# A change to a kernel

A Trainium2 kernel in raw Bass. Each change is traced through the code before it is run; then its result is given, and at the end why.

## The inputs

From the reference program:

~~~python
D_MODEL = 1024
BATCH = 1
SEQ = 512
DEPTH = 2
DEC_BATCH = 8
DEC_SEQ = 8
PAST_LEN = 2048
PAGE_SIZE = 128
N_MIXERS = 2
N_ATTN_LAYERS = (DEPTH + 1) // 2
N_GLA_LAYERS = DEPTH // 2
EPS = 1e-6
WINDOW = 128
HEAD_DIM = 64
N_HEADS = D_MODEL // HEAD_DIM
N_KV_HEADS = 4
GROUP = N_HEADS // N_KV_HEADS
Q_DIM = N_HEADS * HEAD_DIM
KV_DIM = N_KV_HEADS * HEAD_DIM
GLA_HEADS = 4
GLA_DK = D_MODEL // 2
GLA_DV = D_MODEL
GLA_DK_HEAD = GLA_DK // GLA_HEADS
GLA_DV_HEAD = GLA_DV // GLA_HEADS
GLA_GATE_RANK = 16
GLA_GATE_NORMALIZER = 16.0
GLA_CHUNK = 64
GLA_IN_DIM = 2 * GLA_DK + 2 * GLA_DV + GLA_GATE_RANK
D_FF = -(-(8 * D_MODEL) // (3 * 256)) * 256
kernel_name = 'swa_gla_hybrid_decode_step'
_drawn_inputs = setup_inputs
def setup_inputs(seed: int = 0) -> dict:
    key = jax.random.key(seed)
    ks = jax.random.split(key, 18)
    f32 = jnp.float32
    nrm = lambda k, shape, scale: jax.random.normal(k, shape, f32) * scale
    return {
        'x_prompt': nrm(ks[0], (BATCH, SEQ, D_MODEL), 1.0),
        'x_sample': nrm(ks[1], (DEC_BATCH, DEC_SEQ, D_MODEL), 1.0),
        'cache_k': nrm(ks[2], (N_ATTN_LAYERS, DEC_BATCH, WINDOW, N_KV_HEADS, HEAD_DIM), 1.0),
        'cache_v': nrm(ks[3], (N_ATTN_LAYERS, DEC_BATCH, WINDOW, N_KV_HEADS, HEAD_DIM), 1.0),
        'state_gla': nrm(ks[4], (N_GLA_LAYERS, DEC_BATCH, GLA_HEADS, GLA_DK_HEAD, GLA_DV_HEAD), 1.0),
        'norm_mix': 1.0 + nrm(ks[5], (DEPTH, D_MODEL), 0.05),
        'norm_ffn': 1.0 + nrm(ks[6], (DEPTH, D_MODEL), 0.05),
        'norm_final': 1.0 + nrm(ks[7], (D_MODEL,), 0.05),
        'w_attn_in': nrm(ks[8], (N_ATTN_LAYERS, D_MODEL, Q_DIM + 2 * KV_DIM), D_MODEL ** -0.5),
        'w_attn_out': nrm(ks[9], (N_ATTN_LAYERS, Q_DIM, D_MODEL), Q_DIM ** -0.5),
        'attn_sinks': nrm(ks[10], (N_ATTN_LAYERS, N_HEADS), 0.5),
        'w_gla_in': nrm(ks[11], (N_GLA_LAYERS, D_MODEL, GLA_IN_DIM), D_MODEL ** -0.5),
        'w_gla_gate_up': nrm(ks[12], (N_GLA_LAYERS, GLA_GATE_RANK, GLA_DK), GLA_GATE_RANK ** -0.5),
        'b_gla_gate': nrm(ks[13], (N_GLA_LAYERS, GLA_DK), 0.1),
        'gla_out_norm': 1.0 + nrm(ks[14], (N_GLA_LAYERS, GLA_DV_HEAD), 0.05),
        'w_gla_out': nrm(ks[15], (N_GLA_LAYERS, GLA_DV, D_MODEL), GLA_DV ** -0.5),
        'w_ffn_in': nrm(ks[16], (DEPTH, D_MODEL, 2 * D_FF), D_MODEL ** -0.5),
        'w_ffn_out': nrm(ks[17], (DEPTH, D_FF, D_MODEL), D_FF ** -0.5),
    }
def setup_inputs(seed=0):
    import zlib
    import numpy as np
    out = dict(_drawn_inputs(seed))
    spreads = {}
    factors = {}
    for name, (base, spread) in spreads.items():
        noise = np.random.default_rng([zlib.crc32(name.encode()), seed]).standard_normal(out[name].shape)
        drawn = base * np.exp(spread * noise) if base else spread * noise
        out[name] = __import__('jax').numpy.asarray(drawn.astype(out[name].dtype))
    for name, factor in factors.items():
        out[name] = (out[name] * factor).astype(out[name].dtype)
    return out
~~~

## The kernel

This version passes the check below. Parts that the changes do not touch are left out, as marked.

~~~python
from contextlib import ExitStack
import numpy as np
import concourse.bass as bass
from concourse import mybir
F32 = mybir.dt.float32
FR = mybir.dt.float32r
BF16 = mybir.dt.bfloat16
U8 = mybir.dt.uint8
WIDTH = {F32: 4, FR: 4, BF16: 2, U8: 1}
ALU = mybir.AluOpType
ACT = mybir.ActivationFunctionType
P = 128
D = 1024
KC = D // P
NP_TOK = 512
NB, NT = 8, 8
NS_TOK = NB * NT
N = NP_TOK + NS_TOK
H = N // 2
# ... lines 20 to 23 left out
NKV, GRP = 4, 4
# ... lines 25 to 38 left out
NBLK = 189
# ... lines 40 to 42 left out
VG_BANK = (4, 5, 6, 7, 3)
HI_PARTS = [(3, EARLY, True), (O_HALF, B_F2[0] + 24, False),
            (B_F2[0] + 24, B_F1[1] + 2, True), (B_F1[1] + 2, NBLK - 1, False)]
LATER = O_HALF - EARLY
STAGE = 4
PIECE = 256
WARM = 5
RING = 2
# ... lines 51 to 59 left out
        for ph, (f0, f1) in enumerate(PHASES):
# ... lines 61 to 69 left out
ORDER, IN_AT, DOWN_AT = block_order()
# ... lines 71 to 79 left out
COUNT = {n: i + 1 for i, n in enumerate(WHOLE)}
NOT_OWN = [n for n0, n1, own in HI_PARTS if not own for n in range(n0, n1) if n in COUNT] + [NBLK - 1]
# ... lines 82 to 106 left out
        self.sem = sem
# ... lines 108 to 116 left out
class Chain:
    def __init__(self, eng, sem):
        self.eng, self.sem, self.n = eng, sem, 0
    def link(self, ins):
        self.n += 1
        ins.then_inc(self.sem, 1)
        self.eng.wait_ge(self.sem, self.n)
# ... lines 124 to 127 left out
STEPS = attention_steps()
# ... lines 129 to 131 left out
ENDING = [d for d, step in enumerate(STEPS) if step[0] == "s" or step[2] == 1]
O_HALF_A, O_ALL = ENDING.index(STEPS.index(("s", 1))) + 1, len(ENDING)
def o_use(d):
    return min(j for j, last in enumerate(ENDING) if last >= d)
def attention_fills():
# ... lines 137 to 139 left out
    for (kind, m), (early, late) in room.items():
        parts = [(early, i) for i in ((0, 0, 2, 2) if early < 0 else (0, 0, 1, 2))]
        parts += [(late, i) for i in (0, 0, 1, 2)]
        for c, at in enumerate(parts):
# ... lines 144 to 147 left out
    for at, unit in zip(parts, units):
        out.setdefault(at, []).append(unit)
    return out
FILLS = attention_fills()
Q_DONE = {unit[1]: at for (at, _), units in FILLS.items() for unit in units if unit[0] == "q" and unit[2] == KC - 1}
O_DONE = {unit[1]: at for at, units in FILLS.items() for unit in units if unit[0] == "o" and unit[2] == 1}
# ... lines 154 to 160 stand in the diff
    for h in range(GH):
        out += head_blocks(h)
    return out
def head_blocks(h):
# ... lines 165 to 195 left out
def raw(ap):
    return ap.bitcast(F32)
def build(nc, io):
    with ExitStack() as es:
        def sem(name):
            return es.enter_context(nc.semaphore(name))
        arena = es.enter_context(nc.sbuf_tensor("arena", [P, 212800], U8))
        here = [16512]
        def at(name, off, shape, dt=F32):
            return nc.alloc_sbuf_tensor_at(name, shape, dt, offset=off)
# ... lines 206 to 215 left out
        wst = sb("wst", [P, STAGE, 1024])
        x_at.append(here[0])
        whi = sb("whi", [P, RING, 1024], FR)
        x_at.append(here[0])
        wlo = sb("wlo", [P, RING, 1024], FR)
        acc = sb("acc", [P, N])
        rbc = sb("rbc", [P, N])
# ... lines 223 to 225 left out
        mean1 = sb("mean1", [P, P])
        gains = sb("gains", [P, 5, KC])
        rcol = sb("rcol", [P, 8])
        scol = sb("scol", [P, 8])
        epsz = sb("epsz", [P, 2])
        epsc, zero = epsz[:, 0:1], epsz[:, 1:2]
# ... lines 232 to 245 left out
        hhi = at("hhi", hhi_at, [P, FC, N], FR)
        hlo = at("hlo", hlo_at, [P, FC, N], FR)
        tail = take(12480)
        assert here[0] <= 229312, here[0]
# ... lines 250 to 256 stand in the diff
        bhi = at("bhi", r1 + 18432, [P, 3, 4, H], FR)
        thi = at("thi", r2, [P, 4, 4, H], FR)
        t32 = at("t32", r2 + 18432, [P, 3, 4, H])
        tlo = at("tlo", r2 + 18432, [P, 3, 4, H], FR)
# ... lines 261 to 272 left out
        htraw = {i: at(f"h{i}raw", ht_at[j][1], q4) for i, j in (("T1", "T2"), ("T2", "T4"), ("T3", "T3"), ("T4", "T4"))}
        more_hi = at("more_hi", hlo_at + 9216, [P, 3, 512], FR)
        more_at = (hlo_at + 15360, tail + 8064, tail + 10112)
        more_lo = [at(f"more_lo{i}", off, [P, 512], FR) for i, off in enumerate(more_at)]
        more_sum = [at(f"more_sum{i}", off, [P, 512]) for i, off in enumerate(more_at[:2])]
        ring_sum = at("ring_sum", x_at[2], [P, RING, 1024])
# ... lines 279 to 283 left out
        bias = at("bias", r2, [P, 16, 256])
# ... lines 285 to 303 left out
        S = at("S", r2 + 11776, [P, NCH, DV])
# ... lines 305 to 320 left out
        ps = es.enter_context(nc.psum_tensor("ps", [P, 8, 512], F32))
# ... lines 322 to 330 left out
        arrived = [sem(f"weights_arrived{i}") for i in range(STAGE)]
        zeroed = sem("zero_written")
        hi_split = sem("weights_hi_split")
        act_split = sem("weights_hi_split_by_scalar")
# ... lines 335 to 337 left out
        x_new, sq_done, hi_done = sem("x_updated"), sem("squares_done"), sem("x_hi_done")
# ... lines 339 to 358 left out
        h_hi, h_lo = [sem("h_hi0"), sem("h_hi1")], [sem("h_lo0"), sem("h_lo1")]
        b_hi, b_lo = sem("hidden_B11_hi"), sem("hidden_B11_lo")
        d_add = [sem("down_added0"), sem("down_added1")]
        y_done, s_y = sem("y_done"), sem("y_stored")
# ... lines 363 to 369 stand in the diff
        pt_done, pt_read, pv_done = sem("probs_turned"), sem("probs_turned_copied"), sem("pv_done")
        o_hi, o_lo = sem("attn_o_hi"), sem("attn_o_lo")
        unit_done, unit_read = sem("out_unit_done"), sem("out_unit_read")
        even_done = sem("out_even_tile_done")
        silr_done, gates_ready = sem("silu_r_done"), sem("gates_ready")
        sums_spread, samples_spread = sem("sample_squares_spread"), sem("samples_spread")
        s_s0in, s_s0out, s_sp = sem("sample_states_loaded"), sem("sample_states_stored"), sem("prompt_state_stored")
        gp = Tally(sem("gla_tensor"), gla_tensor_events())
        gv = Tally(sem("gla_vector"), gla_vector_events())
# ... lines 379 to 385 stand in the diff
            if n == B_O1 + 2:
                return o1hi[:, :], o1lo[:, :]
            return whi[:, n % RING, :], wlo[:, n % RING, :]
        def used(n):
            return w_used, COUNT[n]
        def added(l, ph, m):
            return (x_new if ph == 2 else d_add[l]), x_updates(l, ph, m)
        def quarter(q, l):
            if q in ("S1", "S2", "A22"):
                i = ("S1", "S2", "A22").index(q)
                return more_hi[:, i, :], more_lo[i][:, :], more_sum[i][:, :] if i < 2 else None
            r = (B_F1[l] + (q in ("S3", "S4"))) % RING
            c = slice(512, 1024) if q in ("A12", "S4") else slice(0, 512)
            return whi[:, r, c], wlo[:, r, c], ring_sum[:, r, c]
# ... lines 400 to 410 left out
        def ring_free(eng, n):
            for l in range(2):
                for ph, u in zip(DOWN_OF, LAST):
                    if n in DOWN_AT[l][ph][0:2]:
                        return eng.wait_ge(product_done[7 if n == DOWN_AT[l][ph][1] else 2], ordinal(l, u))
            eng.wait_ge(*used(n - RING))
# ... lines 417 to 445 left out
        def _(sp):
            w = io["w_blocks"]
            def piece(i):
                c = slice(PIECE * i, PIECE * (i + 1))
                sp.dma_start(wst[:, 0, c], w[0][:, c]).then_inc(s_w0[i] if i < 3 else arrived[0], 16)
            def chunk(c):
                sp.dma_start(x[:, c, :], io["x"][:, c, :]).then_inc(s_x[c], 16)
# ... lines 453 to 459 left out
            sp.dma_start(wst[:, 1, :], w[1]).then_inc(arrived[1], 16)
            chunk(6)
            sp.dma_start(wst[:, 2, :], w[2]).then_inc(arrived[2], 16)
# ... lines 463 to 465 left out
            for name, t in consts:
                sp.dma_start(t[tuple(slice(None) for _ in t.shape)], io[name]).then_inc(s_const, 16)
            sp.dma_start(wst[:, 3, :], w[3]).then_inc(arrived[3], 16)
            sp.dma_start(bias[:, :, :], io["bias"]).then_inc(s_bias, 16)
            for n, (dst, name) in ((STAGE, (ktx[:, :, :, 0:WIN], "ktx")), (STAGE + 1, (Vc[:, :, :], "vc"))):
                sp.wait_ge(*split_of(n - STAGE))
                sp.dma_start(wst[:, n % STAGE, :], w[n]).then_inc(arrived[n % STAGE], 16)
                sp.dma_start(dst, io[name]).then_inc(s_ctx, 16)
            for b in range(4):
                r = slice(32 * b, 32 * b + 32)
                r0 = 64 * (b % 2)
                sp.dma_start(bm[r, :, :], io["bm"][r0:r0 + 32, b // 2::2, :]).then_inc(s_rows, 16)
                for gg in range(2):
                    h = slice(2 * gg, 2 * gg + 2)
                    sp.dma_start(sbias[r, h, :], io["sbias"][32 * gg:32 * gg + 32]).then_inc(s_rows, 16)
                    sp.dma_start(sinks[r, h], io["sinks"][32 * gg:32 * gg + 32]).then_inc(s_rows, 16)
            for n in range(STAGE + 2, O_HALF + STAGE):
                sp.wait_ge(*split_of(n - STAGE))
                if n < B_O0:
                    sp.dma_start(wst[:, n % STAGE, :], w[n]).then_inc(arrived[n % STAGE], 16)
                else:
                    m, c0 = B_O0 + (2 * n - 2 * B_O0) % KC, 512 * (n // O_HALF)
                    sp.dma_start(wst[:, n % STAGE, :].rearrange("p (t c) -> p t c", t=2),
                                 w[m:m + 2, :, c0:c0 + 512].rearrange("t p c -> p t c")
                                 ).then_inc(arrived[n % STAGE], 16)
            def stage_free(n):
                if n in COUNT:
                    sp.wait_ge(*split_of(n))
# ... lines 494 to 496 left out
                sp.wait_ge(summed["S3"], ordinal(l, u))
                if by_transfer(q, u):
                    sp.wait_ge(q_neg[q], transfers(q, l, u))
                else:
                    sp.wait_ge(*low_of(q, l, u))
# ... lines 502 to 513 stand in the diff
            def split(n):
                slot, own = n % STAGE, n in OWN
                if own:
                    pool.wait_ge(arrived[slot], 16 * (n // STAGE + 1))
                    pool.wait_ge(*used(B_O1 - 1 if n == B_O1 + 2 else n - RING))
                    nc.gpsimd.tensor_tensor(ring(n)[0], wst[:, slot, :], zero[:, :].broadcast_to([P, 1024]),
                                            ALU.add).then_inc(hi_split, 1)
                    pool.wait_ge(hi_split, OWN.index(n) + 1)
                else:
                    pool.wait_ge(act_split, NOT_OWN.index(n) + 1)
                hi, lo = ring(n)
                nc.gpsimd.tensor_tensor(lo, wst[:, slot, :], raw(hi), ALU.subtract).then_inc(w_split, 1)
            def quarter_low(q, l, u):
                hi, lo, _ = quarter(q, l)
                n = blocks_of(l, u)[q == "A22"]
                c = slice(0, 512) if q == "A11" else slice(512, 1024)
                if by_transfer(q, u):
                    pool.wait_ge(q_neg[q], transfers(q, l, u))
                    pool.dma_start(lo, io["w_blocks"][ORDER[n]][:, c], accum_op=ALU.add).then_inc(q_moved[q], 16)
                else:
                    pool.wait_ge(q_hi[q], ordinal(l, u))
                    nc.gpsimd.tensor_tensor(lo, wst[:, n % STAGE, c], raw(hi), ALU.subtract).then_inc(q_lo[q], 1)
            def ffn(l):
                for n in range(B_F1[l], IN_AT[l][N_DIRECT]):
                    split(n)
                for ph, us in zip(DOWN_OF, SERIES):
                    quarter_low("A11", l, us[0])
                    quarter_low("A12", l, us[0])
                    for u, nxt in zip(us, us[1:]):
                        quarter_low("A11", l, nxt)
# ... lines 544 to 550 stand in the diff
            for n in list(range(3, EARLY)) + list(range(O_HALF, B_F1[0])):
                split(n)
            ffn(0)
# ... lines 554 to 559 stand in the diff
            def three(out, stat, mov, start, stop, skip=False):
                mm(out, stat[0], mov[0], start=start, stop=False, skip_group_check=skip)
                mm(out, stat[0], mov[1], start=False, stop=False, skip_group_check=skip)
                return mm(out, stat[1], mov[0], start=False, stop=stop, skip_group_check=skip)
            def feature_block(b, n, src, c0, nch, first, last, fresh=None, part=None):
                lo, hi = part or (0, nch)
                w_hi, w_lo = ring(n)
                for c in range(lo, hi):
# ... lines 568 to 570 left out
                    for a in range(2):
                        s = slice(a * H, (a + 1) * H)
                        ins = three(ps[:, b + a, 0:H], (w_hi[:, w], w_lo[:, w]),
                                    (src[0][:, c0 + c, s], src[1][:, c0 + c, s]),
# ... lines 575 to 577 left out
            def tile(n, b, src, before=None):
# ... lines 579 to 581 left out
                feature_block(b, n, src, 0, KC, True, True).then_inc(w_used, 1)
# ... lines 583 to 662 left out
            def scores(d):
                if STEPS[d][0] == "p":
                    _, n, j = STEPS[d]
# ... lines 666 to 705 left out
            def values(d):
# ... lines 707 to 711 left out
                if STEPS[d][0] == "p":
                    _, n, j = STEPS[d]
# ... lines 714 to 798 left out
            def ffn(l):
# ... lines 800 to 856 left out
                def down(ph, m, c0, c1):
                    f0, f1 = PHASES[ph]
                    n = DOWN_AT[l][ph][m]
                    if c0 == 0:
                        pe.wait_ge(*split_of(n))
                        if m >= 2:
                            pe.wait_ge(*added(l, ph, m - 2))
# ... lines 864 to 867 left out
                    for c in range(c0, c1):
# ... lines 869 to 871 left out
                        for a in range(2):
                            s = slice(a * H, (a + 1) * H)
                            hi, lo = hidden_tile(f0 + c)
                            ins = three(ps[:, 2 * (m % 2) + a, 0:H], (whi[:, n % RING, w], wlo[:, n % RING, w]),
# ... lines 876 to 878 left out
                for ph, us in zip(DOWN_OF, SERIES):
# ... lines 880 to 883 left out
                    n_in = PHASES[ph][1] - PHASES[ph][0]
                    down(ph, 0, 0, 2)
                    left_up(before)
                    down(ph, 0, 2, n_in)
                    for m in range(1, KC - 2 if l and ph else KC):
                        down(ph, m, 0, n_in)
# ... lines 890 to 902 stand in the diff
                for i, src in enumerate((gs, sq)):
                    pe.wait_ge(sq_last, 2 * a + i + 1)
                    ins = token_sums(a, src, (False, True)[i])
                ins.then_inc(tok_sums, 1)
# ... lines 907 to 913 stand in the diff
                            pe.wait_ge(*split_of(n))
                            pe.wait_ge(*added(1, 2, m - 2))
# ... lines 916 to 932 stand in the diff
            def gate_pre(h):
                if h == 0:
                    pe.wait_ge(gates_ready, 1)
                else:
                    pe.wait_ge(gv.sem, gv["v", h - 2] if h > 1 else gv["z", 0])
                b = 4 if h else 1
                for a in range(2):
                    ins = mm(ps[:, b + a, 0:H], wz[0:96, h, :], gds[0:96, a * H:(a + 1) * H], start=True, stop=True)
# ... lines 941 to 949 left out
            def scores_and_keys(h):
# ... lines 951 to 955 left out
                for t in range(NQB):
                    ts = slice(t * P, (t + 1) * P)
                    ins = mm(ps[:, 6, ts], k1[:, ts], q1[:, ts], start=True, stop=True)
                ins.then_inc(gp.sem, gp.one("at", h))
                mm(packed(ps[:, 7, 0:P]), k1s[:, :], q1[:, NP_TOK:N], start=True, stop=True).then_inc(gp.sem, gp.one("ats", h))
# ... lines 961 to 1075 left out
        def _(dve):
            chain = Chain(dve, v_chain)
            tt, ts, stt = nc.vector.tensor_tensor, nc.vector.tensor_scalar, nc.vector.scalar_tensor_tensor
# ... lines 1079 to 1115 left out
            def read_values(part, last_block, dst, c0, width, two=False):
                dve.wait_ge(*used(last_block))
                for t in range(TT):
                    m = P if part else min(P, N - t * P)
                    src = ps[0:m, 3 + t // 2, t % 2 * width:(t % 2 + 1) * width] if two else ps[0:m, VG_BANK[t], 0:width]
# ... lines 1121 to 1180 left out
            def biased(d):
# ... lines 1182 to 1185 left out
                if STEPS[d][0] == "p":
                    _, n, j = STEPS[d]
# ... lines 1188 to 1234 left out
            def sample_views(t, bank):
                gg, bh = divmod(t, 2)
                src = ps[:, bank, 0:P].rearrange("p (b j k) -> p j b k", b=4, j=GRP)
# ... lines 1238 to 1285 left out
            def ffn(l):
# ... lines 1287 to 1291 left out
                def up(f):
                    dve.wait_ge(*used(IN_AT[l][f] + 1))
                    dve.wait_ge(silu_done[l], TILES.index(f) + 1)
                    chain.link(tt(gs[:, :], gs[:, :], rbc[:, :], ALU.mult))
                    tt(halves(h32), pair(2), halves(gs), ALU.mult).then_inc(u_read[l], 1)
                def hidden_low(f):
                    dve.wait_ge(h_hi[l], whole_tiles(f))
                    hi, lo = hidden_tile(f)
                    tt(lo, flat_of(f), raw(hi), ALU.subtract).then_inc(h_lo[l], 1)
                def half_low(f):
                    j = f % 4
                    dve.wait_ge(b_hi, turn_of(l, f))
                    tt(h1lo[:, j, :], h32[:, 0:H], raw(h1hi[:, j, :]), ALU.subtract).then_inc(b_lo, 1)
                def hidden_sum(op, f):
# ... lines 1306 to 1319 left out
                    tt(out, a, b, ALU.subtract).then_inc(ht_sum[op], 1)
                def sum_of_hidden_low(op, f):
# ... lines 1322 to 1325 left out
                    tt(htlo[op][:, j, :], htraw[op][:, j, :], raw(hthi[op][:, j, :]), ALU.subtract).then_inc(ht_lo[op], 1)
# ... lines 1327 to 1338 left out
                def token_sum(op, a, b):
                    _, _, out = operand(op)
                    tt(out, a, b, ALU.subtract).then_inc(t_summed, 1)
                def operand_low(op):
                    hi, lo, flat = operand(op)
                    dve.wait_ge(op_hi, 7 * l + HIGHS.index(op) + 1)
                    tt(lo, flat, raw(hi), ALU.subtract).then_inc(op_lo[op], 1)
# ... lines 1346 to 1356 left out
                def sum_s1(u):
                    n = blocks_of(l, u)[1]
                    dve.wait_ge(arrived[n % STAGE], 16 * (n // STAGE + 1))
                    weight_sum("S1", u, stage(u, "21"), stage(u, "22"), ALU.add)
                def sum_s2(u):
                    n = blocks_of(l, u)[0]
                    dve.wait_ge(arrived[n % STAGE], 16 * (n // STAGE + 1))
# ... lines 1364 to 1368 left out
                def last_a22_low(u):
                    hi, lo, _ = quarter("A22", l)
                    dve.wait_ge(q_hi["A22"], ordinal(l, u))
                    tt(lo, stage(u, "22"), raw(hi), ALU.subtract).then_inc(q_lo["A22"], 1)
                def sum_low(q, u):
# ... lines 1374 to 1378 left out
                    tt(lo, flat, raw(hi), ALU.subtract).then_inc(q_lo[q], 1)
                def bank_of(u):
                    return 4 + ordinal(l, u) % 2
                def left_hidden(u):
# ... lines 1383 to 1385 left out
                    dve.wait_ge(silu_done[l], TILES.index(f) + 1)
                    tt(h32[:, 0:H], ps[:, bank_of(u), 0:H], gs[:, 0:H], ALU.mult).then_inc(seven_read, 1)
                def left_x(u):
                    dve.wait_ge(product_done[4], ordinal(l, u))
                    xm = x[:, 2 * u[2] + 1, 0:H]
                    tt(xm, ps[:, bank_of(u), 0:H], xm, ALU.add).then_inc(seven_read, 1)
                def top(u):
                    o = ordinal(l, u)
                    if u[0] == "in":
# ... lines 1395 to 1400 left out
                        tt(gs[:, 0:H], ps[:, 6, 0:H], kept[:, 0, :], ALU.add).then_inc(top_read, 1)
                        dve.wait_ge(product_done[3], o)
                        dve.wait_ge(copied[6], o)
                        tt(gs[:, H:N], ps[:, 7, 0:H], kept[:, 2, :], ALU.add).then_inc(top_read, 1)
# ... lines 1405 to 1412 left out
                    tt(xl, ps[:, 6, 0:H], xl, ALU.add).then_inc(top_read, 1)
                    dve.wait_ge(product_done[3], o)
                    tt(xr, ps[:, 7, 0:H], xr, ALU.add).then_inc(top_read, 1)
                def corner(u):
                    o = ordinal(l, u)
                    dve.wait_ge(copied[5], o)
                    if u[0] == "in":
# ... lines 1420 to 1422 left out
                        tt(h32[:, H:N], ps[:, bank_of(u), 0:H], kept[:, 1, :], ALU.add).then_inc(corner_read, 1)
                        return
                    xr = x[:, 2 * u[2] + 1, H:N]
                    chain.link(tt(xr, xr, kept[:, 1, :], ALU.add))
                    dve.wait_ge(product_done[7], o)
                    tt(xr, ps[:, bank_of(u), 0:H], xr, ALU.add).then_inc(corner_read, 1)
                def right_hidden(u):
                    f = u[1]
                    dve.wait_ge(silu_done[l], TILES.index(f) + 1)
                    dve.wait_ge(corner_read, ordinal(l, u))
                    out = htraw["T3"][:, f % 4, :] if in_halves(u) and first_half(f) else h32[:, H:N]
                    ins = tt(out, h32[:, H:N], gs[:, H:N], ALU.mult)
# ... lines 1435 to 1437 left out
                        hidden_sum("T2", f)
                        hidden_sum("T3", f)
                def down(ph, m):
                    dve.wait_ge(*used(DOWN_AT[l][ph][m]))
# ... lines 1442 to 1447 stand in the diff
                gate(0)
                normed_x(0, 4)
                up(0)
                normed_x(4, KC)
# ... lines 1452 to 1568 left out
            tt(gd[0:RANK, :].rearrange("p (a n) -> p a n", a=2), ps[0:RANK, 0:2, 0:H],
               rbc[0:RANK, :].rearrange("p (a n) -> p a n", a=2),
               ALU.mult).then_inc(tile_read.sem, tile_read.one("gate", 0))
# ... lines 1572 to 1575 left out
            tt(gds[32:32 + RANK, :], gd[0:RANK, :], raw(gds[0:RANK, :]), ALU.subtract).then_inc(gates_ready, 1)
# ... lines 1577 to 1614 left out
            def products(h):
                dve.wait_ge(tile_read.sem, tile_read["k", h])
                dve.wait_ge(ga.sem, ga["e1", h])
                tt(q1[:, :], q1[:, :], QK[:, 2 * h, :], ALU.mult).then_inc(gv.sem, gv.one("q1", h))
# ... lines 1619 to 1622 left out
            def carried(h):
                dve.wait_ge(ga.sem, ga["e3", h])
                tt(q2[:, :], q2[:, :], QK[:, 2 * h, :], ALU.mult).then_inc(gv.sem, gv.one("q2", h))
# ... lines 1626 to 1658 left out
                dve.wait_ge(gp.sem, gp["at", h])
# ... lines 1660 to 1745 left out
            for m in range(KC):
                dve.wait_ge(*used(B_O1 + m))
                add_projection(3, m)
                if m == 2:
# ... lines 1750 to 1785 stand in the diff
                scaled(1, m)
        @block.scalar
        def _(act):
            chain = Chain(act, a_chain)
            fn = nc.scalar.activation
            def chunk(t, m):
                return t[:, m, :] if isinstance(m, int) else t[:, bass.ds(m, 1), :]
            def gain(k, m):
                return gains[:, k, m:m + 1] if isinstance(m, int) else gains[:, k, bass.ds(m, 1)]
            def prepare(k, m, first=False):
                if k:
                    act.wait_ge(x_new, m + (KC * (k - 1) + 1))
                if k < 4:
                    fn(chunk(xhi, m), chunk(x, m), ACT.Copy, scale=gain(k, m)).then_inc(hi_done, 1)
                if k or not first:
                    act.wait_ge(acc_done, m + KC * k)
                fn(sq[:, :] if isinstance(m, int) else sq[:, :].unsqueeze(1), chunk(x, m),
                   ACT.Square).then_inc(sq_done, 1)
            def rms(k, b, columns):
                act.wait_ge(norm_mm, k + 1)
                ins = fn(halves(std), pair(b), ACT.Sqrt, bias=epsc[:, :])
                if columns:
                    fn(scol[:, 0:NQB], ps[:, 2, 0:2 * NQB].rearrange("p (t e) -> p t e", e=2)[:, :, 0], ACT.Sqrt,
                       bias=epsc[:, :])
                    m = P if k == 2 else NS_TOK
                    ins = fn(scol[0:m, NQB:TT], ps[0:m, 2, 2 * NQB:2 * NQB + 1], ACT.Sqrt, bias=epsc[0:m, :])
                ins.then_inc(std_done, 1)
            def early(n):
                act.wait_ge(arrived[n % STAGE], 16 * (n // STAGE + 1))
                act.wait_ge(w_used, n - (RING - 1))
                fn(whi[:, n % RING, :], wst[:, n % STAGE, :], ACT.Copy).then_inc(early_hi, 1)
            act.dma_start(gains[:, :, :], io["gains"]).then_inc(s_gain, 16)
            for c in range(1, KC, 2):
                act.dma_start(x[:, c, :], io["x"][:, c, :]).then_inc(s_x[c], 16)
            act.wait_ge(zeroed, 1)
            fn(scol[:, 7:8], zero[:, :], ACT.Copy)
            def high(m):
                act.wait_ge(s_x[m], 16)
                fn(xhi[:, m, :], x[:, m, :], ACT.Copy, scale=gains[:, 0, m:m + 1]).then_inc(hi_done, 1)
            def squares(m):
                if m:
                    act.wait_ge(acc_done, m)
                fn(sq[:, :], x[:, m, :], ACT.Square).then_inc(sq_done, 1)
            for m in range(4):
                act.wait_ge(s_w0[m] if m < 3 else arrived[0], 16)
                c = slice(PIECE * m, PIECE * (m + 1))
                fn(whi[:, 0, c], wst[:, 0, c], ACT.Copy).then_inc(first_hi, 1)
# ... lines 1833 to 1838 left out
            fn(whi[:, 1, :], wst[:, 1, :], ACT.Copy).then_inc(first_hi, 1)
            for m in range(4, KC):
                high(m)
                squares(m - 1)
                if m == KC - 2:
                    act.wait_ge(arrived[2], 16)
                    act.wait_ge(w_used, 1)
                    fn(whi[:, 0, :], wst[:, 2, :], ACT.Copy).then_inc(first_hi, 1)
# ... lines 1847 to 1850 left out
            fn(bias[:, :, :], bias[:, :, :], ACT.Copy, scale=-1.0).then_inc(bias_turned, 1)
            act.dma_start(io["k_kept"], io["k_cache"][:, NT:WIN, :]).then_inc(s_out, 16)
            act.dma_start(io["v_kept"], io["v_cache"][:, NT:WIN, :]).then_inc(s_out, 16)
# ... lines 1854 to 1856 left out
            fn(sbias[:, :, :], sbias[:, :, :], ACT.Copy, scale=-1.0).then_inc(bias_turned, 1)
            act.wait_ge(tile_read.sem, tile_read["K", 1])
            act.dma_start(io["k_new"], KT[:, :, NP_TOK - WIN:N]).then_inc(s_out, 16)
            act.dma_start(io["v_new"][0:P, :], V[:, NQB - 1, :]).then_inc(s_out, 16)
            act.dma_start(io["v_new"][P:P + NS_TOK, :], V[0:NS_TOK, NQB, :]).then_inc(s_out, 16)
# ... lines 1862 to 1883 left out
            def o_high(d):
# ... lines 1885 to 1887 left out
                if STEPS[d][0] == "p":
                    n = STEPS[d][1]
                    fn(hhi[:, n, 0:NP_TOK], ps[:, bank, :], ACT.Copy).then_inc(o_hi, 1)
                else:
                    gg, bh = divmod(STEPS[d][1], 2)
                    src = ps[:, bank, 0:P].rearrange("p (b j k) -> p j b k", b=4, j=GRP)
                    tok = slice(NP_TOK + 32 * bh, NP_TOK + 32 * bh + 32)
                    fn(hhi[:, GRP * gg:GRP * (gg + 1), tok].rearrange("p j (b k) -> p j b k", b=4), src,
                       ACT.Copy).then_inc(o_hi, 1)
            def late_split(n):
                act.wait_ge(arrived[n % STAGE], 16 * (n // STAGE + 1))
                ring_free(act, n)
                fn(whi[:, n % RING, :], wst[:, n % STAGE, :], ACT.Copy).then_inc(act_split, 1)
# ... lines 1901 to 1921 left out
            def ffn(l):
# ... lines 1923 to 1943 left out
                def operand_high(op):
                    hi, _, flat = operand(op)
# ... lines 1946 to 2048 left out
            for dst, name in ((q1[:, 0:NQB * P], "cm"), (q2[:, :], "scanm")):
                act.dma_start(dst, io[name]).then_inc(s_glac, 16)
            for j in range(4):
                r, q = slice(32 * j, 32 * j + SPREAD), slice(SPREAD * j, SPREAD * j + SPREAD)
                act.dma_start(k1[r, 0:NS_TOK], io["cms"][q, :]).then_inc(s_glac, 16)
                act.dma_start(k1[r, NS_TOK:NS_TOK + 2], io["km1"][q, 2 * j:2 * j + 2]).then_inc(s_glac, 16)
            rms(2, 0, True)
            def log_term(h):
# ... lines 2057 to 2059 left out
                fn(t2[:, :], t2[:, :], ACT.Exp, scale=-1.0).then_inc(ga.sem, ga.one("exp", h))
                act.wait_ge(ga.sem, ga["exp", h])
                fn(t2[:, :], t2[:, :], ACT.Ln, bias=1.0).then_inc(ga.sem, ga.one("ln", h))
            def decays(h):
# ... lines 2064 to 2067 left out
                fn(q1[:, :], t1[:, :], ACT.Exp, scale=g).then_inc(ga.sem, ga.one("e1", h))
                fn(k1[:, :], t1[:, :], ACT.Exp, scale=-g).then_inc(ga.sem, ga.one("e2", h))
                act.wait_ge(gv.sem, gv["d2", h])
                fn(k2[:, :], t2[:, :], ACT.Exp, scale=g).then_inc(ga.sem, ga.one("ek", h))
# ... lines 2072 to 2074 left out
            def decay_in(h):
# ... lines 2076 to 2078 left out
                fn(q2[:, :], bb[:, h % 2, :], ACT.Exp, scale=1.0 / 16.0).then_inc(ga.sem, ga.one("e3", h))
# ... lines 2080 to 2083 left out
            act.dma_start(S0[:, :, :], io["s0"][0]).then_inc(s_s0in, 16)
            def output_hi(h):
                for d, y in enumerate((t1, t2)):
                    act.wait_ge(gv.sem, gv[f"yt{d}", h])
                    fn(hhi[:, 2 * h + d, :], y[:, :], ACT.Copy).then_inc(ga.sem, ga.one(f"hi{d}", h))
            def turned_keys(h):
# ... lines 2090 to 2094 left out
                fn(ke[:, NQB, :], ps[:, 5, 0:P], ACT.Copy).then_inc(ga.sem, ga.one("ke", h))
# ... lines 2096 to 2108 left out
            for h in range(GH):
                ahead = head_blocks(h)
                nxt = h + 1 < GH
                for j in range(4):
# ... lines 2113 to 2117 left out
                    if j == 0:
                        if h:
                            act.wait_ge(gv.sem, gv["v", h - 1])
                            act.dma_start(io["s_sample"][h - 1], S0[:, :, :]).then_inc(s_s0out, 16)
# ... lines 2122 to 2124 left out
                    if j == 1:
                        if h:
                            act.wait_ge(s_s0out, 16 * h)
                            act.dma_start(S0[:, :, :], io["s0"][h]).then_inc(s_s0in, 16)
                        turned_keys(h)
                    if j == 2:
# ... lines 2131 to 2133 left out
                        act.dma_start(io["s_prompt"][h], S[:, NCH - 1, :]).then_inc(s_sp, 16)
# ... lines 2135 to 2137 left out
            for m in range(KC):
                prepare(3, m, m == 0)
            act.wait_ge(gv.sem, gv["v", GH - 1])
            act.dma_start(io["s_sample"][GH - 1], S0[:, :, :]).then_inc(s_s0out, 16)
# ... lines 2142 to 2152 stand in the diff
    t["epsc"] = np.full((P, 1), EPS, f)
    t["mean1"] = np.full((P, P), 1.0 / D, f)
    t["ident"] = np.eye(P, dtype=f)
    dist = np.arange(P)[:, None] + WIN - np.arange(2 * WIN)[None]
    ok = (dist >= 0) & (dist <= WIN)
    heads = [8 * (n // 4) + 4 * hd + n % 4 for n in range(8) for hd in range(2)]
    t["bias"] = np.stack([np.where(ok, -SLOPES[h] * dist.astype(f), f(NEG)).astype(f) for h in heads], 1)
# ... lines 2160 to 2166 left out
    t["km1"] = (np.arange(NS_TOK)[:, None] // NT == np.arange(NB)[None]).astype(f)
    s, q = np.arange(P)[:, None], np.arange(P)[None]
    t["cm"] = np.tile(((s // CH == q // CH) & (s <= q)).astype(f), (1, 4))
    s, q = np.arange(NS_TOK)[:, None], np.arange(NS_TOK)[None]
# ... lines 2171 to 2179 left out
def weight_blocks(w_attn_in, w_attn_out, w_gla_in, w_gla_out, w_ffn_in, w_ffn_out):
    out = []
    def add(a):
# ... lines 2183 to 2213 left out
def kernel(x_prompt, x_sample, cache_k, cache_v, state_gla, norm_mix, norm_ffn, norm_final,
# ... lines 2215 to 2240 left out
    io = {k: nc.dram_tensor(k + "_in", v.shape, mybir.dt.from_np(v.dtype), kind="ExternalInput").ap()
# ... lines 2242 to 2245 left out
    for k, shape in outs.items():
        io[k] = nc.dram_tensor(k + "_out", shape, F32, kind="ExternalOutput").ap()
# ... lines 2248 to 2260 left out
~~~

## The check

Each version is built for the chip and then run in the instruction-level simulator with its race detector on. The run must end, and the outputs must be finite and agree with the reference within bounds. A version can fail by a data race, a semaphore race, a deadlock, NaN or inf, wrong values, a read of memory that it has not written, or a refusal by the build. The simulator fills memory that was never written with NaN and refuses most reads of bytes that still belong to an earlier tile.

## Change 1, to the kernel above

~~~diff
--- before.py
+++ after.py
@@ -154,7 +154,9 @@
 SPLIT_AT = {6 + i: 2 * i - 1 for i in range(10)}
 O_BANK = (4, 2, 0)
 LATE_SPLIT_AT = {16: ND - 1, 17: ND}
-COLS = [(c * P, min(P, H - c * P)) for c in range(-(-H // P))]
+TOKENS = (slice(0, 3 * P), slice(3 * P, N))
+COLS = ([(c * P, P) for c in range(3)], [(0, P), (P, NS_TOK)])
+BY_POOL = (0, 1, 2)
 LAST_TILES = (KC - 2, KC - 1)
 def tiles_in_order():
     out = [("K", 0), ("K", 1)] + [("Q", n) for n in range(8)] + [("gate", 0), ("q", 0), ("k", 0)]
@@ -250,7 +252,7 @@
         gs = at("gs", tail, [P, N])
         h32 = at("h32", tail + 2304, [P, N])
         kept = at("kept", tail + 4608, [P, 3, H])
-        diags = [at("diag0", tail + 2304, [P, len(COLS), P]), at("diag1", tail + 4608, [P, len(COLS), P])]
+        diags = [at("diag0", tail + 2304, [P, 3, P]), at("diag1", tail + 4608, [P, 3, P])]
         r1, r2 = hhi_at + KC * N * 4, hlo_at + KC * N * 4
         xn = at("xn", r1, [P, KC, N])
         xnl = at("xnl", r1, [P, KC, N], FR)
@@ -363,7 +365,9 @@
         last_half = sem("last_tile_half_done")
         last_read, sq_last = sem("last_tile_read"), sem("last_squares_done")
         tok_sums, tok_std, diag_done = sem("token_sums_done"), sem("token_rms_done"), sem("diagonal_done")
-        rb_done = sem("inv_rms_spread")
+        rb_done, rb_copied = sem("inv_rms_spread"), sem("inv_rms_copied")
+        x_gained, y_pool = sem("last_x_gained"), sem("y_by_gpsimd")
+        late_lows = sem("last_blocks_lo")
         v_chain, a_chain = sem("vector_chain"), sem("scalar_chain")
         s_ktx = sem("new_keys_placed")
         sc_done, sm_done, ex_done, pr_done = sem("scores_done"), sem("scores_biased"), sem("exp_done"), sem("probs_done")
@@ -379,7 +383,11 @@
         ga = Tally(sem("gla_scalar"), gla_scalar_events())
         v_read = Tally(sem("v_tiles_read"), [(part, t) for part in range(3) for t in range(TT)])
         block = es.enter_context(nc.Block())
+        def by_vector(n):
+            return n >= DOWN_AT[1][2][2]
         def split_of(n):
+            if by_vector(n):
+                return late_lows, n - DOWN_AT[1][2][2] + 1
             return ((w_split, n + 1) if n < EARLY else (early_split, n + 1 - EARLY) if n < O_HALF
                     else (w_split, COUNT[n] - LATER))
         def ring(n):
@@ -502,12 +510,9 @@
             for n in range(O_HALF + STAGE, NBLK):
                 stage_free(n - STAGE)
                 sp.dma_start(wst[:, n % STAGE, :], w[ORDER[n]]).then_inc(arrived[n % STAGE], 16)
-            for m in range(KC):
-                sp.wait_ge(y_done, m + 1)
-                sp.dma_start(io["y"][:, m, 0:H], x[:, m, 0:H]).then_inc(s_y, 16)
-            for m in range(KC):
-                sp.wait_ge(y_done, KC + m + 1)
-                sp.dma_start(io["y"][:, m, H:N], x[:, m, H:N]).then_inc(s_y, 16)
+            for i, (a, m) in enumerate([(0, m) for m in range(3, KC)] + [(1, m) for m in range(KC)]):
+                sp.wait_ge(y_done, i + 1)
+                sp.dma_start(io["y"][:, m, TOKENS[a]], x[:, m, TOKENS[a]]).then_inc(s_y, 16)
             sp.wait_ge(s_y, 16 * 2 * KC)
         @block.gpsimd
         def _(pool):
@@ -544,7 +549,8 @@
                         quarter_low("A22", l, u)
                         quarter_low("A12", l, nxt)
                     for n in DOWN_AT[l][ph]:
-                        split(n)
+                        if not by_vector(n):
+                            split(n)
             nc.gpsimd.memset(zero[:, :], 0.0).then_inc(zeroed, 1)
             pool.wait_ge(zeroed, 1)
             pool.wait_ge(w_split, 3)
@@ -554,6 +560,11 @@
             for n in range(B_VG, B_F1[1]):
                 split(n)
             ffn(1)
+            pool.wait_ge(rb_copied, 1)
+            for i, m in enumerate(BY_POOL):
+                pool.wait_ge(x_gained, i + 1)
+                nc.gpsimd.tensor_tensor(x[:, m, TOKENS[0]], x[:, m, TOKENS[0]], rbc[:, TOKENS[0]], ALU.mult
+                                        ).then_inc(y_pool, 1)
         @block.tensor
         def _(pe):
             mm = nc.tensor.matmul
@@ -890,13 +901,14 @@
                 if l:
                     last_down()
             def token_sums(a, src, last):
-                for c, (t0, m) in enumerate(COLS):
-                    ins = mm(ps[0:m, 4 + a, 2 * c:2 * c + 2], src[:, a * H + t0:a * H + t0 + m], mean1[:, 0:2],
+                for c, (t0, m) in enumerate(COLS[a]):
+                    t0 += TOKENS[a].start
+                    ins = mm(ps[0:m, 4 + a, 2 * c:2 * c + 2], src[:, t0:t0 + m], mean1[:, 0:2],
                              start=last is None and c == 0, stop=last is True, skip_group_check=True)
                 return ins
             def spread(a, bank):
                 pe.wait_ge(diag_done, a + 1)
-                for c, (t0, m) in enumerate(COLS):
+                for c, (t0, m) in enumerate(COLS[a]):
                     ins = mm(ps[:, bank, t0:t0 + m], mean1[0:m, :], diags[a][0:m, c, 0:m], start=True, stop=True)
                 ins.then_inc(rb_done, 1)
             def last_sums(a):
@@ -907,7 +919,7 @@
             def last_down():
                 f0, f1 = PHASES[2]
                 for a in range(2):
-                    s = slice(a * H, (a + 1) * H)
+                    s, n_tok = TOKENS[a], TOKENS[a].stop - TOKENS[a].start
                     for i, m in enumerate(LAST_TILES):
                         n = DOWN_AT[1][2][m]
                         if a == 0:
@@ -916,17 +928,16 @@
                         for c in range(f1 - f0):
                             hi, lo = hidden_tile(f0 + c)
                             w = slice(c * P, (c + 1) * P)
-                            ins = three(ps[:, 2 * i + a, 0:H], (whi[:, n % RING, w], wlo[:, n % RING, w]),
+                            ins = three(ps[:, 2 * i + a, 0:n_tok], (whi[:, n % RING, w], wlo[:, n % RING, w]),
                                         (hi[:, s], lo[:, s]), c == 0, c == f1 - f0 - 1)
-                            if a == 1 and i == 0 and c == 3:
-                                last_sums(0)
-                            if a == 1 and i == 1 and c == 4:
-                                spread(0, 6)
                         ins.then_inc(last_half, 1)
+                        if a == 1 and i == 0:
+                            last_sums(0)
                     if a == 0:
                         pe.wait_ge(acc_done, KC * 5 - 2)
                         for half in range(2):
                             token_sums(half, acc, None)
+                spread(0, 6)
                 last_sums(1)
                 spread(1, 7)
             ffn(0)
@@ -1442,6 +1453,11 @@
                     if ph:
                         dve.wait_ge(seven_read, ordinal(l, LAST[1]))
                     tt(cols(x, m), pair(2 * (m % 2)), cols(x, m), ALU.add).then_inc(added(l, ph, m)[0], 1)
+                    if l and ph:
+                        n = DOWN_AT[1][2][m + 2]
+                        dve.wait_ge(act_split, NOT_OWN.index(n) + 1)
+                        tt(wlo[:, n % RING, :], wst[:, n % STAGE, :], raw(whi[:, n % RING, :]), ALU.subtract
+                           ).then_inc(late_lows, 1)
                     if ph:
                         prepare(k + 1, m, m == 0)
                 first, second = UNITS[0:2]
@@ -1750,36 +1766,38 @@
                     sequence_states(GH - 1)
             ffn(1)
             def last_tile(a, i):
-                s, m, o = slice(a * H, (a + 1) * H), LAST_TILES[i], 2 * a + i + 1
+                s, m, o = TOKENS[a], LAST_TILES[i], 2 * a + i + 1
                 dve.wait_ge(last_half, o)
-                tt(x[:, m, s], ps[:, 2 * i + a, 0:H], x[:, m, s], ALU.add).then_inc(last_read, 1)
+                tt(x[:, m, s], ps[:, 2 * i + a, 0:s.stop - s.start], x[:, m, s], ALU.add).then_inc(last_read, 1)
                 dve.wait_ge(last_read, o)
                 tt((gs, sq)[i][:, s], x[:, m, s], x[:, m, s], ALU.mult).then_inc(sq_last, 1)
             def diagonal(a):
                 dve.wait_ge(tok_std, a + 1)
                 col = 4 * a
-                nc.vector.reciprocal(rcol[:, col:col + 2], scol[:, col:col + 2])
-                chain.link(nc.vector.reciprocal(rcol[0:COLS[2][1], col + 2:col + 3],
-                                                scol[0:COLS[2][1], col + 2:col + 3]))
-                for c, (_, m) in enumerate(COLS):
+                if a == 0:
+                    chain.link(nc.vector.reciprocal(rcol[:, 0:3], scol[:, 0:3]))
+                else:
+                    nc.vector.reciprocal(rcol[:, 4:5], scol[:, 4:5])
+                    chain.link(nc.vector.reciprocal(rcol[0:NS_TOK, 5:6], scol[0:NS_TOK, 5:6]))
+                for c, (_, m) in enumerate(COLS[a]):
                     ins = ts(diags[a][0:m, c, 0:m], ident[0:m, 0:m], rcol[0:m, col + c:col + c + 1], float(D),
                              ALU.mult, ALU.mult)
                 ins.then_inc(diag_done, 1)
             def scaled(a, m):
-                s = slice(a * H, (a + 1) * H)
-                stt(x[:, m, s], x[:, m, s], gains[:, 4, m:m + 1], ps[:, 6 + a, 0:H], ALU.mult, ALU.mult
+                s = TOKENS[a]
+                stt(x[:, m, s], x[:, m, s], gains[:, 4, m:m + 1], ps[:, 6 + a, 0:s.stop - s.start], ALU.mult, ALU.mult
                     ).then_inc(y_done, 1)
             dve.wait_ge(acc_done, KC * 5 - 2)
             last_tile(0, 0)
             last_tile(0, 1)
             last_tile(1, 0)
             diagonal(0)
+            last_tile(1, 1)
             dve.wait_ge(rb_done, 1)
-            last_tile(1, 1)
-            for m in range(3):
-                scaled(0, m)
+            scaled(0, 3)
+            scaled(0, 4)
             diagonal(1)
-            for m in range(3, KC):
+            for m in range(5, KC):
                 scaled(0, m)
             dve.wait_ge(rb_done, 2)
             for m in range(KC):
@@ -2142,11 +2160,19 @@
             act.wait_ge(s_s0out, 16 * GH)
             act.wait_ge(s_sp, 16 * GH)
             ffn(1)
-            for a in range(2):
-                act.wait_ge(tok_sums, a + 1)
-                fn(scol[:, 4 * a:4 * a + 2], ps[:, 4 + a, 0:4:2], ACT.Sqrt, bias=epsc[:, :])
-                fn(scol[0:COLS[2][1], 4 * a + 2:4 * a + 3], ps[0:COLS[2][1], 4 + a, 4:5], ACT.Sqrt,
-                   bias=epsc[0:COLS[2][1], :]).then_inc(tok_std, 1)
+            act.wait_ge(sq_done, KC * 4 + len(BY_POOL))
+            for m in BY_POOL:
+                fn(x[:, m, TOKENS[0]], x[:, m, TOKENS[0]], ACT.Copy, scale=gains[:, 4, m:m + 1]).then_inc(x_gained, 1)
+            act.wait_ge(tok_sums, 1)
+            fn(scol[:, 0:3], ps[:, 4, 0:6:2], ACT.Sqrt, bias=epsc[:, :]).then_inc(tok_std, 1)
+            act.wait_ge(rb_done, 1)
+            fn(rbc[:, TOKENS[0]], ps[:, 6, TOKENS[0]], ACT.Copy).then_inc(rb_copied, 1)
+            act.wait_ge(tok_sums, 2)
+            fn(scol[:, 4:5], ps[:, 5, 0:1], ACT.Sqrt, bias=epsc[:, :])
+            fn(scol[0:NS_TOK, 5:6], ps[0:NS_TOK, 5, 2:3], ACT.Sqrt, bias=epsc[0:NS_TOK, :]).then_inc(tok_std, 1)
+            for i, m in enumerate(BY_POOL):
+                act.wait_ge(y_pool, i + 1)
+                act.dma_start(io["y"][:, m, TOKENS[0]], x[:, m, TOKENS[0]]).then_inc(s_y, 16)
 def tables():
     f = np.float32
     t = {}
~~~

### Trace

1. The hunks, in order.
- Constants: `COLS` becomes per-part, `TOKENS` is 0:384 and 384:576, and `BY_POOL` is (0, 1, 2).
- `diags`: second extent is now a literal 3.
- Semaphores: `rb_copied`, `x_gained`, `y_pool`, `late_lows` are added.
- `by_vector`/`split_of`: the last six down blocks are counted on `late_lows`.
- SP: y stores in a new order, 13 of them.
- Pool: skips those six splits, and multiplies x tiles 0..2 by `rbc` at the end.
- PE: `token_sums`, `spread`, `last_down` use banks 0..7 with widths 384/192. `last_sums(0)` and `spread(0, 6)` move.
- DVE: makes the six `wlo` blocks, and the tail is reordered.
- ACT: gains x 0..2, takes Sqrt from banks 4 and 5, copies bank 6 to `rbc`, issues three stores.

2. Shapes. N = 576, so the parts are 384 and 192 wide. `ps[:, 2 * i + a, 0:n_tok]` takes 1536 or 768 bytes, inside a 2 KiB bank. `diags` holds 3*128*4 = 1536 bytes, as before. `COLS[1]` is (0,128),(128,64), and `t0 += TOKENS[a].start` gives 384 and 512; 512+64 = 576 ends exactly at N. Spread for a=1 writes bank 7 columns 0:192, which `scaled(1, m)` reads as `0:s.stop - s.start`. The shapes agree.

3. Token sums. For a=0 the columns are 0, 2, 4 of bank 4, and `ps[:, 4, 0:6:2]` reads those into `scol[:, 0:3]`. For a=1 columns 0 and 2 of bank 5 go to `scol[:, 4:5]` and `scol[0:64, 5:6]`, and `col = 4 * a` reads rcol 4 and 5. `start` is only on c == 0 of the acc pass. The Trainium skill's PSUM page says the first such matmul clears the bits of the whole bank, so c = 1, 2 overwrite fresh columns and later passes add. Correct sums result.

4. Late low blocks. Does DVE overwrite a `wlo` slot that PE still reads? For m = 0, n is the block of m = 2. DVE waits `act_split`, and ACT's `late_split` waits `ring_free`, whose last line is `eng.wait_ge(*used(n - RING))`, before it writes `whi` and increments. The slot is free by then, and `arrived` was waited by ACT as well. PE then waits `late_lows` 1 through `split_of`. Last trip m = 5: the block of m = 7, value 6. SP's `stage_free(n - STAGE)` for block 188 waits on 184, whose position is m = 3 if the six blocks are consecutive, giving `late_lows` 2, made at m = 1. The formula needs those blocks consecutive up to `NBLK - 1`; `block_order` is left out.

5. Could the new DVE wait deadlock? DVE adds m, increments `x_new`, then waits for ACT's split of m + 2. ACT's `prepare(4, m)` needs `x_new` for m, already given, and `acc_done` for m - 1. A cycle would need ACT to prepare m + 1 before splitting m + 2; ACT's `ffn` order is left out, so nothing printed shows it. Pool skips only the last blocks, so earlier `COUNT` values are unaffected.

6. In-place gain on x. `act.wait_ge(sq_done, KC * 4 + len(BY_POOL))` waits for 35: norms 0..3 give 32, and tiles 0, 1, 2 of the last norm give 33..35. Those squares have then read x[:, 0..2]. Their input was waited through `x_new`. Pool waits `x_gained` 1..3, then writes, and ACT stores after `y_pool` 1..3. DVE's `scaled(1, m)` touches columns 384:576 only. The order is closed by `act.wait_ge(y_pool, i + 1)` before each store.

7. Tail progress. PE: halves 1, 2, acc sums, half 3, then `last_sums(0)` needs `sq_last` 1 and 2, which DVE gives from `last_half` 1 and 2. ACT gives `tok_std` 1; DVE does `diagonal(0)`, then `last_tile(1, 1)` on half 4. PE does `spread(0, 6)` on `diag_done` 1, giving `rb_done` 1, then `last_sums(1)` on `sq_last` 3, 4. ACT copies bank 6, then does `tok_std` 2; DVE does `diagonal(1)`; `rb_done` 2 follows. No cycle.

8. Stores. DVE's y_done sequence is (0,3),(0,4),(0,5..7),(1,0..7); SP's list is the same 13. ACT adds 3, so 16 * 16 = 256 = `16 * 2 * KC`. Only the full total is waited, so issue from two queues does no harm.

9. Operands. Pool reads x and `rbc`, both SBUF; the bank-6 data goes through ACT first, as GpSimd cannot reach PSUM. The DVE subtract uses SBUF operands all starting at partition 0. `rbc`'s earlier DVE readers precede `diag_done`, which leads to `rb_done`. These are legal.

10. Bank 6: who reads it, and when? ACT has `act.wait_ge(rb_done, 1)` and then `fn(rbc[:, TOKENS[0]], ps[:, 6, TOKENS[0]], ACT.Copy)`. DVE has `dve.wait_ge(rb_done, 1)` and then `scaled(0, 3)` and `scaled(0, 4)`, each with in1 `ps[:, 6, 0:384]` on all partitions. Both engines are released by the same increment from PE. Is there another wait between them? DVE never waits on `rb_copied`; only Pool does. DVE's next wait that depends on ACT is `tok_std` 2, in `diagonal(1)`, after both scaled calls. ACT's copy waits on no y_done. So the two streams are unordered.

11. Are they likely to overlap? DVE's `last_tile(1, 1)` depends on half 4, which PE finishes before `spread(0, 6)`. If DVE is done with it, both reads begin at once; if not, the ACT copy begins first and DVE follows close behind. The copy covers 384 elements, and DVE makes two reads of 384. The Trainium skill's PSUM page counts a ScalarE read against a VectorE read on one bank and quadrant as a collision, and says the readers mostly get wrong data. All four quadrants are shared. Before the change only DVE read bank 6 here.

12. Other banks in the tail. ACT's Sqrt reads banks 4 and 5, while DVE reads 0..3, 6, 7. PE writes bank 7 while DVE reads 6. Bank 6 is the single shared one.

13. Weighing. Arithmetic, counts and stores close. The unseen orders (ACT's `ffn`, `block_order`) leave some doubt but show no fault. What stands is the unordered pair of reads of PSUM bank 6, released by one increment. It is read against read, so a checker looking only for a write would let it through, which keeps a pass quite possible; in that case the riskiest new access would be the `wlo` write, closed by `used(n - RING)`. The forecast is a PSUM bank conflict between ACT's copy and DVE's `scaled(0, 3)`.

Verdict before the run: it fails with a data race (chance of passing: 42 in 100).

### Result

The version failed with a data race.

~~~text
PsumBankConflict: PSUM bank conflict (core 0): Activation READ(ps) and the earlier DVE READ(ps) both use PSUM bank 6, partitions 0-31, and nothing orders them: the earlier instruction is DVE instruction #1521 and engine Activation is only synchronized with DVE instructions through #1517.
Prior Instruction I-14674 : DVE TensorScalarPtr out=[dt.float32@x_49_set+2304:[[4608, 128], [1, 384]]] in=[dt.float32@x_49_set+2304:[[4608, 128], [1, 384]], dt.float32@gains_60_set+36:[[40, 128], [1, 1]], dt.float32@ps_set+3072:[[4096, 128], [1, 384]]] op0=AluOpType.mult reverse0=False op1=AluOpType.mult reverse1=False apply_transpose=False is_tensor_scalar_addr=False is_scalar_tensor_tensor=True is_tensor_tensor_scan=False negate_second_output=False  update:S[y_done]++1
Current Instruction I-17207 : ACT Activation wait:S[inv_rms_spread]>=1 out=[dt.float32@rbc_56_set:[[576, 128], [1, 384]]] in=[dt.float32@ps_set+3072:[[4096, 128], [1, 384]], 0, 1, 0] func=ActivationFunctionType.Copy  update:S[inv_rms_copied]++1
~~~

## Trying a fix

Step 10 found this: bank 6 is read by ACT's copy (I-17207) and by DVE, both released by `rb_done`. DVE #1521, at x offset 2304, is `scaled(0, 4)`; ACT is synchronized only through #1517. DVE must wait for `rb_copied` before `scaled(0, 3)`, which also covers later reads.

~~~diff
--- before.py
+++ after.py
@@ -1795,4 +1795,5 @@
             last_tile(1, 1)
             dve.wait_ge(rb_done, 1)
+            dve.wait_ge(rb_copied, 1)
             scaled(0, 3)
             scaled(0, 4)
~~~

ACT increments `rb_copied` when its copy completes, so all five `scaled(0, m)` reads of bank 6 follow it. The copy needs `tok_sums` 1 and `rb_done` 1, neither of which depends on a later DVE instruction, so no cycle arises. Bank 7 has only DVE as reader in the tail. The risk left is a hidden second fault in the `late_lows` blocks or the in-place gain of x, whose neighbours are partly left out; a pass is likelier. Chance of passing: 86 in 100.

The patched version passed the check.

The pass confirms that the added wait puts `scaled(0, 3)` to `scaled(0, 7)` behind ACT's read of bank 6; the patched version was not run on a chip. The patch cures the fault and keeps the whole change. It gives up the overlap of that copy with DVE's first two `scaled` calls; `diagonal(1)` already came after the copy, through `tok_std` 2. ACT could instead wait for `y_done` 2 before the copy, since the last three calls come behind `tok_std` 2; no run tested that.

## Why change 1 failed

The rule is on the Trainium skill's PSUM page, and the check enforces it: two engines that use one bank and quadrant must be ordered, reads against reads included. A shared producer's increment orders each reader after the write, not one reader after the other. Before the change DVE alone read bank 6 here, in its own program order. A chip would be harmed if the reads overlap: the page reports an error status and mostly wrong data for colliding readers.

The trace in hindsight. The forecast was right, and step 10 decided it. Step 13 picked `scaled(0, 3)`, while the message reports `scaled(0, 4)`, a call that step 10 names too; both were equally unordered.

Step 13's hope for "a checker looking only for a write" does not apply here: the check rejects two unordered reads as well.

Steps 4 and 5 rested on the left-out `block_order` and ACT `ffn`; the patched version passes with those lines unchanged, so the check raised no fault there. Recounted and standing: 13 + 3 = 16 stores, 256 in all; `sq_done` 35. The value `late_lows` 2 before block 188 also stands if, as step 4 assumes, the last six blocks are consecutive.

To carry over. When a change gives a second engine a read of a PSUM bank, check that waits, direct or through other engines, order each of its reads against the other engine's reads in the same quadrants; a shared semaphore from the producer orders each after the write and leaves the two reads free to collide.
